# A change to a kernel

A Trainium2 kernel in Tile. Each change is traced through the code before it is run; then its result is given, and at the end why.

## The inputs

From the reference program:

~~~python
D_MODEL = 2048
BATCH = 1
SEQ = 512
DEPTH = 1
D_M = D_MODEL
N_M_HEADS = 8
M_V_DIM = D_M // N_M_HEADS
M_QK_DIM = M_V_DIM // 2
D_QK = N_M_HEADS * M_QK_DIM
D_G = D_MODEL
N_G_HEADS = 8
G_DIM = D_G // N_G_HEADS
D_MIX = D_M + D_G
CHUNK = 128
CONV_W = 4
EPS = 1e-6
COL_SIZES = (D_QK, D_QK, D_M, D_M, D_M, N_M_HEADS, N_M_HEADS, D_G, D_G, D_G)
D_IN = sum(COL_SIZES)
_first_inputs = first_inputs
_narrow_inputs = first_inputs
DEPTH_2 = 2
N_META = 16
D_MIX_2 = D_MODEL
CONV_W_2 = D_MIX_2 // 4
CONV_K = 31
HEAD_DIM = 64
N_HEADS = (D_MIX_2 // 2) // HEAD_DIM
N_KV = 4
GROUP = N_HEADS // N_KV
ATT_W = N_HEADS * HEAD_DIM
KV_W = N_KV * HEAD_DIM
WINDOW = 128
BLOCK = 128
ROT_DIM = HEAD_DIM // 4
ROPE_THETA = 500000.0
LRU_W = D_MIX_2 // 4
LRU_HEADS = 8
LRU_HEAD_DIM = LRU_W // LRU_HEADS
LRU_CONV_K = 4
LRU_C = 8.0
IN_WIDTHS = (CONV_W_2, CONV_W_2, CONV_W_2,
             ATT_W, KV_W, KV_W, ATT_W,
             LRU_W, LRU_W)
IN_TOTAL = sum(IN_WIDTHS)
LN_EPS = 1e-5
def setup_inputs(seed=0):
    out = dict(first_inputs(seed))
    for name, value in second_inputs(seed + 1).items():
        if name != "x":
            out[name + "_2"] = value
    return out
def setup_inputs(seed=0):
    import zlib
    import numpy as np
    out = dict(_drawn_inputs(seed))
    spreads = {}
    factors = {'ln_in_g_2': 2.855,
     'conv_dw_b_2': 8.0,
     'conv_ln_g_2': 52.567,
     'conv_ln_b_2': 53.044,
     'conv_pw_b_2': 38.531,
     'attn_sinks_2': 47.819,
     'lru_conv_b_2': 7.919,
     'lru_ba_2': 196.26,
     'lru_bx_2': 64.0,
     'ln_in_b_2': 3.76}
    for name, (base, spread) in spreads.items():
        noise = np.random.default_rng([zlib.crc32(name.encode()), seed]).standard_normal(out[name].shape)
        drawn = base * np.exp(spread * noise) if base else spread * noise
        out[name] = __import__('jax').numpy.asarray(drawn.astype(out[name].dtype))
    for name, factor in factors.items():
        out[name] = (out[name] * factor).astype(out[name].dtype)
    return out
~~~

## The kernel

This version passes the check below. Parts that the changes do not touch are left out, as marked.

~~~python
import numpy as np
from contextlib import ExitStack
import concourse.bass as bass
import concourse.tile as tile
from concourse import mybir
from concourse._compat import with_exitstack
from concourse.masks import make_identity
F32 = mybir.dt.float32
F32R = mybir.dt.float32r
I32 = mybir.dt.int32
BF16 = mybir.dt.bfloat16
AF = mybir.ActivationFunctionType
ALU = mybir.AluOpType
AX = mybir.AxisListType
PSUM = bass.MemoryType.PSUM
DRAM = bass.MemoryType.DRAM
P = 128
D = 2048
KT = D // P
S = 512
NCH = S // P
NH = 8
NEG = -1e30
META = 16
L2 = S + META
SLOT = L2 + 2
HALF = L2 // 2
PO = 512 - HALF
NSLOT = 62
KB = P + META
VW = 258
ADD, SUB, MUL, MAXOP, MINOP = ALU.add, ALU.subtract, ALU.mult, ALU.max, ALU.min
class Ctx:
    pass
def copy_hi_lo(nc, hi, lo, src):
    a = nc.scalar.copy(hi, src)
    b = nc.vector.tensor_tensor(lo, src, hi.bitcast(F32), op=SUB)
    return a, b
def rsqrt_newton(nc, y, x, tmp, seed):
    nc.vector.tensor_scalar(seed, x.bitcast(I32), -0.5, 1597463007.0, MUL, ADD)
    cur = seed.bitcast(F32)
    for _ in range(3):
        nc.vector.scalar_tensor_tensor(tmp, cur, -0.5, cur, MUL, MUL)
        nc.vector.tensor_tensor(tmp, tmp, x, op=MUL)
        nc.vector.scalar_tensor_tensor(y, tmp, 1.5, cur, ADD, MUL)
        cur = y
def log1p_of_unit(nc, out, e, pool, shape, tag):
    d = pool.tile(shape, F32, tag=tag, name="l1d")
    t = pool.tile(shape, F32, tag=tag, name="l1t")
    nc.vector.tensor_scalar(d, e, 2.0, None, ADD)
    nc.vector.reciprocal(d, d)
    nc.vector.tensor_tensor(t, e, d, op=MUL)
    nc.vector.tensor_tensor(d, t, t, op=MUL)
    nc.vector.tensor_scalar(out, d, 2.0 / 15.0, 2.0 / 13.0, MUL, ADD)
    for n in (11, 9, 7, 5, 3, 1):
        nc.vector.tensor_tensor(out, out, d, op=MUL)
        nc.vector.tensor_scalar(out, out, 2.0 / n, None, ADD)
    nc.vector.tensor_tensor(out, out, t, op=MUL)
class Net:
    def __init__(self, ctx, tc, a):
        self.ctx, self.tc, self.nc, self.a = ctx, tc, tc.nc, a
        nc = self.nc
        self.share, self.turn, self.third, self.wmore = False, 0, 0, None
        self.params, self.raw = {}, [None] * KT
        pool = lambda name, bufs, **k: ctx.enter_context(tc.tile_pool(name=name, bufs=bufs, **k))
        self.const = pool("const", 1)
        self.big = pool("big", NSLOT)
        self.wraw = pool("wraw", 3)
        self.whi = pool("whi", 2)
# ... lines 70 to 74 left out
        self.ident = self.const.tile([P, P], F32, name="ident")
        make_identity(nc, self.ident)
        self.ones = self.const.tile([P, P], F32, name="ones")
        nc.vector.memset(self.ones, 1.0)
    def slot(self, n=L2, dt=F32, name="slot"):
        return self.big.tile([P, n], dt, tag="big", name=name)
    def acc(self):
        return self.pacc.tile([P, 1024], F32, tag="acc", name="acc")
    def bank(self, name="sm"):
        return self.psm.tile([P, 512], F32, tag="sm", name=name)
    def after(self, ins, other):
        self.tc.add_manual_dep(ins.ins, other.ins.name, mybir.DependencyInfo(mybir.DependencyClass.NoSync, mybir.DependencyReason.DATA),
                               reason="slots in order")
    def weights(self, view, more=None):
        nc = self.nc
        n = view.shape[2]
        shape = [P, view.shape[1], n + (more.shape[2] if more is not None else 0)]
        raw = self.wraw.tile(shape, F32, tag="raw", name="raw")
# ... lines 93 to 95 left out
        whi, wlo = self.whi, self.wlo
# ... lines 97 to 100 left out
        hi = whi.tile(shape, F32R, tag="hi", name="whi")
        lo = wlo.tile(shape, F32R, tag="lo", name="wlo")
# ... lines 103 to 105 left out
        eng.tensor_tensor(lo, raw, hi.bitcast(F32), op=SUB)
        return hi, lo
    def mm3(self, outs, wh, wl, xh, xl, first, last):
        mm = self.nc.tensor.matmul
        for o, s in outs:
            mm(o, wh, xh[:, s], start=first, stop=False)
        for o, s in outs:
            mm(o, wh, xl[:, s], start=False, stop=False)
        for o, s in outs:
            mm(o, wl, xh[:, s], start=False, stop=last)
    def stack(self, name, parts, pool=None, rows=None):
        nc = self.nc
        n = sum(int(np.prod(p.shape)) // P for p in parts)
        if rows is None:
            rows = self.const.tile([P, P], F32, tag="stackrows", name=name + "_rows")
        at = 0
        for p in parts:
            k = int(np.prod(p.shape)) // P
            src = p
            if len(p.shape) == 2:
                src = p.rearrange("a b -> (a b)")
            nc.gpsimd.dma_start(rows[at:at + k, :], src.rearrange("(k p) -> k p", p=P))
            at += k
        ps = self.bank()
        nc.tensor.transpose(ps[:, :n], rows[:n, :], self.ident[:n, :n])
        out = (pool or self.const).tile([P, n], F32, name=name)
        nc.vector.tensor_copy(out, ps[:, :n])
        return out
    def bcast_rows(self, cols, n, ps):
        for c in range(n):
            self.nc.tensor.matmul(ps[:, c * P:(c + 1) * P], cols[:, c:c + 1].to_broadcast([P, P]), self.ident,
                                  start=True, stop=True)
        return ps[:, :n * P]
    def block1(self):
        nc, a, tc = self.nc, self.a, self.tc
        with ExitStack() as ctx:
            pool = lambda name, bufs, **k: ctx.enter_context(tc.tile_pool(name=name, bufs=bufs, **k))
            self.w2k = pool("w2k", 5)
            self.w4k = pool("w4k", 4)
            self.sm1 = pool("sm1", 2)
            self.cst1 = pool("cst1", 1)
            self.xT = self.dram.tile([KT, P, S], F32, name="xT")
            self.norm_w = self.stack("nw", [a["norm_w"]], rows=self.slot(P, name="rows"))
            self.cw = self.stack("prmcw", [a["conv_w"]], rows=self.slot(P, name="rows"))
            nc.vector.tensor_scalar(self.cw, self.cw, 0.5, None, MUL)
# ... lines 151 to 155 left out
            self.cb = self.const.tile([P, KT], F32, name="cb")
            nc.vector.tensor_scalar(self.cb, cb, 0.5, None, MUL)
            self.mw4 = self.const.tile([P, KT], F32, name="mw4")
# ... lines 159 to 164 left out
    def load_x(self):
        nc, a = self.nc, self.a
        x = a["x"].rearrange("o t d -> (o t) d")
        ss = self.cst1.tile([P, NCH, 4], F32, name="ss")
# ... lines 169 to 176 left out
        for j in range(4):
            xt = [xts[j, c] for c in range(NCH)]
            for c, t in enumerate(xt):
                junk = self.w2k.tile([P, S], F32, tag="w2k", name="junk")
# ... lines 181 to 197 left out
    def norm_x(self):
        nc = self.nc
        ms = self.cst1.tile([P, NCH], F32, name="ms")
        nc.vector.tensor_reduce(ms, self.ss, AX.X, ADD)
        nc.vector.tensor_scalar(ms, ms, 1.0 / D, 1e-6, MUL, ADD)
        r, tmp, seed = (self.cst1.tile([P, NCH], dt, name=n) for n, dt in (("r", F32), ("rt", F32), ("ri", I32)))
# ... lines 204 to 206 left out
        for k in range(KT):
            xs = self.w2k.tile([P, S], F32, tag="w2k", name="xs")
# ... lines 209 to 212 left out
    def proj1(self, col):
        w = self.a["w_in"][:, col:col + 256].rearrange("(k p) c -> p k c", p=P)
        ps = self.acc()
        for kc in range(KT // 4):
            wh, wl = self.ahead.pop(0) if self.ahead else self.weights(w[:, kc * 4:kc * 4 + 4, :])
            for k4 in range(4):
                k = kc * 4 + k4
                for j in range(2):
                    self.mm3([(ps[:, j * S:(j + 1) * S], slice(0, S))], wh[:, k4, j * P:(j + 1) * P],
                             wl[:, k4, j * P:(j + 1) * P], self.Xh[k], self.Xl[k], k == 0, k == KT - 1)
        return ps
    def proj1_tok(self, col, more=None):
        mm = self.nc.tensor.matmul
# ... lines 226 to 234 left out
        for k0, k1 in zip(bounds, bounds[1:]):
# ... lines 236 to 246 left out
    def gates1(self, gs):
# ... lines 248 to 252 left out
        ps = self.bank("gps")
        for c in range(NCH):
            nc.tensor.transpose(ps[:64, c * P:(c + 1) * P], gt[:, c].rearrange("p a b -> p (a b)"), self.ident)
        bi = c1.tile([NH, 1], F32, name="bi")
        bf = c1.tile([NH, 1], F32, name="bf")
        nc.gpsimd.dma_start(bi, a["b_igate"].rearrange("(h o) -> h o", o=1))
        nc.gpsimd.dma_start(bf, a["b_fgate"].rearrange("(h o) -> h o", o=1))
        tmp = lambda n: self.w2k.tile([NH, S], F32, tag="w2k", name=n)
# ... lines 261 to 275 left out
        m = c1.tile([NH, NCH + 1], F32, name="m")
        nc.vector.memset(m, 0.0)
        sf = c1.tile([NH, NCH], F32, name="sf")
        for c in range(NCH):
            s = slice(c * P, (c + 1) * P)
            L = slice((c + 1) * P - 1, (c + 1) * P)
# ... lines 282 to 291 left out
        ps = self.bank("g4ps")
# ... lines 293 to 295 left out
        self.ga = c1.tile([P, NCH, NH], F32, name="ga")
        nc.vector.tensor_copy(self.ga, pv[:, :, 0:NH])
        self.gx = c1.tile([P, 3, NCH, NH], F32, name="gx")
        for i in range(3):
            nc.scalar.activation(self.gx[:, i], pv[:, :, 32 * (i + 1):32 * (i + 1) + NH], AF.Exp)
        dg = c1.tile([NH, NH, NCH], F32, name="dg")
        nc.vector.tensor_tensor(dg, sf[:, None, :].to_broadcast([NH, NH, NCH]),
                                self.ident[:NH, :NH, None].to_broadcast([NH, NH, NCH]), op=MUL)
        ps = self.bank("sfps")
        nc.tensor.matmul(ps[:, :NH * NCH], self.ones[:NH, :], dg.rearrange("p h c -> p (h c)"), start=True, stop=True)
        self.sfb = c1.tile([P, NH, NCH], F32, name="sfb")
# ... lines 307 to 309 left out
        self.negI = c1.tile([NH, NH], F32R, name="negI")
        nc.vector.tensor_scalar(self.negI, self.ident[:NH, :NH], -1.0, None, MUL)
        self.cmask = c1.tile([P, P], F32, name="cmask")
# ... lines 313 to 315 left out
    def conv_silu(self, ps, ch, scale, rb=None):
        nc = self.nc
        if rb is not None:
            t = self.w2k.tile([P, S], F32, tag="w2k", name="psr")
# ... lines 320 to 322 left out
        acc = self.w2k.tile([P, S], F32, tag="w2k", name="cacc")
# ... lines 324 to 333 left out
    def mlstm_all(self):
        nc = self.nc
        for pair in range(NH // 2):
# ... lines 337 to 345 left out
            for j in range(2):
                h = pair * 2 + j
                vps = self.proj1_tok(2048 + h * 256, 8192 if h == 0 else None)
                va = [self.w4k.tile([P, NCH, VW], F32R, tag="w4k", name=n) for n in ("vh", "vl")]
# ... lines 350 to 364 left out
                for i in range(2):
                    z = zps[:, i * S:(i + 1) * S]
                    th = self.w2k.tile([P, S], F32, tag="w2k", name="thz")
# ... lines 368 to 372 left out
    def mlstm_head(self, h, q, k, va, y):
        nc = self.nc
        mm = nc.tensor.matmul
        w2k = lambda n: self.w2k.tile([P, S], F32, tag="w2k", name=n)
# ... lines 377 to 386 left out
        E = w2k("E")
# ... lines 388 to 392 left out
        Eh, El = (self.w2k.tile([P, S], F32R, tag="w2k", name=n) for n in ("Eh", "El"))
# ... lines 394 to 397 left out
        kh, kl = (self.sm1.tile([P, NCH - 1, P], F32R, tag=n, name=n, bufs=1) for n in ("kh", "kl"))
# ... lines 399 to 402 left out
        num = self.w4k.tile([P, NCH, 257], F32, tag="w4k", name="num")
        vh, vl = va
        C = None
        for c in range(NCH):
# ... lines 407 to 410 left out
            else:
                ips = self.bank("ips")
                self.mm3([(ips[:, :VW], slice(0, VW))], qh[:, C4[c]], ql[:, C4[c]], *Cs, True, True)
                t2 = self.sm1.tile([P, 257], F32, tag="t2", name="t2")
                nc.scalar.activation(t2, ips[:, :257], AF.Copy, scale=self.gx[:, 0, c, h:h + 1])
                nc.vector.tensor_tensor(num[:, c], nps[:, :257], t2, op=ADD)
            if c < NCH - 1:
                dps = self.bank("dps")
                self.mm3([(dps[:, :VW], slice(0, VW))], kh[:, c], kl[:, c], vh[:, c], vl[:, c], True, True)
                Cn = self.sm1.tile([P, VW], F32, tag="C", name="C")
# ... lines 421 to 424 left out
                C = Cn
                Cs = [self.sm1.tile([P, VW], F32R, tag=n, name=n, bufs=1) for n in ("Ch", "Cl")]
                copy_hi_lo(nc, *Cs, C)
        t4 = lambda n, dt=F32: self.tiny.tile([P, NCH], dt, tag=n, name=n)
# ... lines 429 to 433 left out
        for c in range(NCH):
            junk = self.sm1.tile([P, 256], BF16, tag="junk", name="junk", bufs=1)
# ... lines 436 to 447 left out
    def sgu_all(self):
        nc, a = self.nc, self.a
        mm = nc.tensor.matmul
        for h in range(NH):
            ws = self.sm1.tile([P, P], F32, tag="ws", name="ws", bufs=1)
# ... lines 453 to 457 left out
            wsT = self.sm1.tile([P, P], F32, tag="wsT", name="wsT", bufs=1)
            nc.vector.tensor_scalar(wsT, wps[:, :P], 0.5, None, MUL)
            mm(wps[:, P:2 * P], self.ones, wsT, start=True, stop=True)
            bs = self.sm1.tile([P, P], F32, tag="bs", name="bs", bufs=1)
            nc.gpsimd.dma_start(bs, a["b_spatial"][h:h + 1, :].to_broadcast([P, P]))
            nc.vector.tensor_scalar(bs, bs, 0.5, None, MUL)
            add = self.sm1.tile([P, 2, P], F32, tag="add", name="add", bufs=1)
# ... lines 465 to 468 left out
            vg = self.w4k.tile([P, NCH, 256], F32, tag="w4k", name="vg")
            nc.scalar.activation(vg, vps, AF.Gelu_apprx_tanh)
            bn = self.tiny.tile([P, NCH, 6], F32, tag="bn", name="bn")
            mv = self.tiny.tile([P, NCH, 2], F32, tag="mv", name="mv")
# ... lines 473 to 475 left out
            t4 = lambda n, dt=F32: self.tiny.tile([P, NCH], dt, tag=n, name=n)
# ... lines 477 to 479 left out
            for c in range(NCH):
                nc.vector.tensor_scalar(vg[:, c], vg[:, c], mv[:, c, 0:1], r[:, c:c + 1], SUB, MUL)
            ups = self.proj1(8208 + h * 256)
            y = []
            for i in range(2):
                t = self.slot(S, name="yg")
                nc.scalar.activation(t, ups[:, i * S:(i + 1) * S], AF.Gelu_apprx_tanh)
                y.append(t)
            for i in range(2):
                sps = self.bank("svps")
                for c in range(NCH):
                    mm(sps[:, c * P:(c + 1) * P], vg[:, c, i * P:(i + 1) * P], wsT, start=True, stop=True)
                sv = self.w2k.tile([P, S], F32, tag="w2k", name="sv")
                nc.vector.scalar_tensor_tensor(
                    sv.rearrange("p (c t) -> p c t", c=NCH), sps.rearrange("p (c t) -> p c t", c=NCH),
                    self.sgw[:, 2 * h + i:2 * h + i + 1], add[:, i][:, None, :].to_broadcast([P, NCH, P]), MUL, ADD)
                nc.vector.tensor_tensor(y[i], y[i], sv, op=MUL)
            zps = self.proj1(12304 + h * 256)
            for i in range(2):
                z = zps[:, i * S:(i + 1) * S]
                th = self.w2k.tile([P, S], F32, tag="w2k", name="thz")
# ... lines 501 to 504 left out
    def out1(self):
# ... lines 506 to 509 left out
        CG = 4
        def split(k):
            yh, yl = self.slot(S, F32R, "yh"), self.slot(S, F32R, "yl")
            copy_hi_lo(nc, yh, yl, self.y[k])
            return yh, yl
        ahead = []
        for at in range(0, KT, CG):
# ... lines 517 to 545 left out
            for j in range(CG):
# ... lines 547 to 559 left out
                sq, sq2 = (self.w2k.tile([P, S], F32, tag="w2k", name=n) for n in ("sq", "sq2"))
# ... lines 561 to 569 left out
        t = lambda nm, dt=F32: self.tiny.tile([P, n], dt, tag=nm, name=nm)
# ... lines 571 to 581 left out
        for row, col, meta in ((self.A, A, 1.0), (self.B, B, 0.0)):
            nc.gpsimd.memset(row[:, :META], meta)
            self.token_bcast(row[:, META:], col, self.chunks(0, S))
    def raw_split(self, i, z, g, b, t0):
        nc = self.nc
        h, lo = self.slot(SLOT, F32R, "rh"), self.slot(SLOT, F32R, "rl")
# ... lines 588 to 591 left out
        parts = [(slice(L2, L2 + 1), g[:, c]), (slice(L2 + 1, L2 + 2), b[:, c])]
        if t0:
            parts.append((slice(0, t0), self.meta[:, i]))
        for s, src in parts:
            nc.gpsimd.tensor_copy(h[:, s], src)
            nc.gpsimd.tensor_tensor(lo[:, s], src, h[:, s].bitcast(F32), op=SUB)
        self.raw[i] = (h, lo)
# ... lines 599 to 606 left out
        h, lo = self.slot(L2, F32R, "Hh"), self.slot(L2, F32R, "Hl")
# ... lines 608 to 611 left out
    def taken(self, ps):
        t = self.slot(SLOT, name="xr")
        self.nc.scalar.copy(t, ps)
        return t
    def from_raw(self, t):
        nc = self.nc
        x = t[:, :L2]
        nc.vector.tensor_tensor(x, x, self.A, op=MUL)
        nc.vector.scalar_tensor_tensor(x, self.B, t[:, L2:L2 + 1], x, MUL, ADD)
        nc.vector.tensor_scalar(x, x, t[:, L2 + 1:], None, ADD)
        return x
    def chunks(self, t0, t1):
        return [(s, min(s + P, t1)) for s in range(t0, t1, P)]
    def token_sums(self, sums, chunks):
        nc = self.nc
        n, m = len(chunks), len(sums)
        ps = self.bank("stps")
        st = self.tiny.tile([P, m, n], F32, tag="st%d" % (m * n), name="st")
# ... lines 630 to 641 left out
    def variance(self, v, mean, meansq):
        nc = self.nc
        nc.vector.tensor_tensor(v, mean, mean, op=MUL)
        nc.vector.tensor_tensor(v, meansq, v, op=SUB)
        nc.vector.tensor_scalar(v, v, 0.0, None, MAXOP)
    def token_bcast(self, out, col, chunks):
        nc = self.nc
        for b in range(0, len(chunks), NCH):
            part = chunks[b:b + NCH]
            ps = self.bank("bcps")
            at = part[0][0]
            for c, (s, e) in enumerate(part):
                nc.tensor.matmul(ps[:, s - at:e - at], col[:e - s, b + c:b + c + 1].to_broadcast([e - s, P]),
                                 self.ident[:e - s, :e - s], start=True, stop=True)
            w = part[-1][1] - at
            nc.scalar.copy(out[:, at:at + w], ps[:, :w])
    def meta_norm(self):
        nc, a = self.nc, self.a
        t = self.w4k.tile([META, D // 2], F32, tag="w4k", name="mt0")
        t2 = self.w4k.tile([META, D // 2], F32, tag="w4k", name="mt1")
        bn = self.tiny.tile([META, 4, 6], F32, tag="bn", name="mbn")
        mv = self.tiny.tile([META, 2], F32, tag="mv", name="mmv")
# ... lines 664 to 668 left out
        q = lambda nm, dt=F32: self.tiny.tile([META, 1], dt, tag=nm, name=nm)
# ... lines 670 to 672 left out
        ps = self.bank("mtps")
        for i, x in enumerate((t, t2)):
            nc.vector.tensor_scalar(x, x, mv[:, 0:1], r, SUB, MUL)
            for j in range(KT // 2):
                k = i * KT // 2 + j
                nc.tensor.transpose(ps[:, k * META:(k + 1) * META], x[:, j * P:(j + 1) * P], self.ident[:META, :META])
        self.meta = self.const.tile([P, KT, META], F32, name="meta")
        for k in range(KT):
            nc.vector.tensor_scalar(self.meta[:, k], ps[:, k * META:(k + 1) * META], self.lng[:, k:k + 1], None, MUL)
    def block2(self):
        nc, a, tc = self.nc, self.a, self.tc
        with ExitStack() as ctx:
            pool = lambda name, bufs, **k: ctx.enter_context(tc.tile_pool(name=name, bufs=bufs, **k))
            self.c2 = pool("c2", 1)
            self.w2 = pool("w2", 4)
            self.wmore = pool("wmore", 1)
            self.sp = pool("sp", 4)
            self.kp = pool("kp", 2)
            self.s2 = pool("s2", 2)
            c2 = self.c2
            self.cos = c2.tile([P, L2], F32, name="cos")
            self.sin = c2.tile([P, L2], F32, name="sin")
            nc.gpsimd.dma_start(self.cos, a["c_cos"])
            nc.gpsimd.dma_start(self.sin, a["c_sin"])
            self.band = c2.tile([P, 2, KB], F32, name="band")
# ... lines 698 to 702 left out
            self.mband = c2.tile([META, META], F32, name="mband")
# ... lines 704 to 706 left out
            self.own = c2.tile([P, NH], F32, name="own")
# ... lines 708 to 712 left out
            self.rep = c2.tile([META, NH, META], F32, name="rep")
            nc.vector.tensor_copy(self.rep, self.ident[:META, None, :META].to_broadcast([META, NH, META]))
            for l in range(2):
                self.layer(l, l == 1)
    def proj2(self, l, name, col, rows, xh, xl, t0=0, t1=L2, nc_=1):
        nk = rows // P
        w = self.a[name][l][:, col:col + nc_ * P].rearrange("(k p) c -> p k c", p=P)
        n, h = t1 - t0, (t1 - t0) // 4 * 2
        outs, views = [], []
        for _ in range(nc_):
# ... lines 723 to 730 left out
        for kc in range(0, nk, kk):
# ... lines 732 to 737 left out
        return views[0] if nc_ == 1 else views
    def inproj2(self, l, col, t0=0):
        return self.proj2(l, "w_in_2", col, D, self.Hh, self.Hl, t0)
    def W2(self, name="w2"):
        return self.w2.tile([P, L2], F32, tag="w2", name=name)
    def layer_params(self, l):
        nc, a = self.nc, self.a
        A = lambda n: a[n + "_2"][l]
        pa = self.stack("dw%d" % l, [A("conv_dw_w")])
        nc.vector.tensor_scalar(pa, pa, 0.5, None, MUL)
        pb = self.stack("lp%d" % l, [A(n) for n in ("conv_dw_b", "conv_ln_g", "conv_ln_b", "conv_pw_b", "lru_conv_w",
                                              "lru_conv_b", "lru_ba", "lru_bx", "lru_lambda", "ln_post_g",
                                              "ln_post_b")])
        at = 0
        p = {"dw": pa.rearrange("p (j c) -> p j c", c=4)}
        for n, w in (("dwb", 4), ("clg", 4), ("clb", 4), ("pwb", 4), ("lcw", 16), ("lcb", 4), ("ba", 4), ("bx", 4),
                     ("lam", 4), ("pg", 16), ("pb", 16)):
            p[n] = pb[:, at:at + w]
            at += w
        t = lambda n, w: self.const.tile([P, w], F32, name="%s%d" % (n, l))
        nc.vector.tensor_scalar(pb[:, 4:16], pb[:, 4:16], 0.5, None, MUL)
        p["ban"] = t("ban", 4)
        nc.vector.tensor_scalar(p["ban"], p["ba"], -1.0, None, MUL)
        nc.vector.tensor_scalar(p["bx"], p["bx"], 0.5, None, MUL)
        q = lambda n: self.tiny.tile([P, 4], F32, tag=n, name=n)
        ab, e, lp = q("lab"), q("le"), q("llp")
        nc.scalar.activation(ab, p["lam"], AF.Abs)
        nc.scalar.activation(e, ab, AF.Exp, scale=-1.0)
        log1p_of_unit(nc, lp, e, self.tiny, [P, 4], "l1p")
        nc.vector.tensor_scalar(ab, p["lam"], -1.0, 0.0, MUL, MAXOP)
        nc.vector.tensor_tensor(lp, lp, ab, op=ADD)
        p["clp"], p["cln"] = t("clp", 4), t("cln", 4)
        nc.vector.tensor_scalar(p["clp"], lp, 4.0, None, MUL)
        nc.vector.tensor_scalar(p["cln"], lp, -4.0, None, MUL)
        p["sink"], p["sink8"] = t("sink", 16), t("sinkx", 16)
        nc.gpsimd.dma_start(p["sink"], a["attn_sinks_2"][l:l + 1, :].to_broadcast([P, 16]))
        nc.vector.tensor_scalar(p["sink8"], p["sink"], 8.0, None, MUL)
        self.params[l] = p
    def layer(self, l, last):
        nc, a = self.nc, self.a
        t0 = META if last else 0
# ... lines 779 to 783 left out
        raw = lambda col: self.proj2(l, "w_in_2", col, D, [r[0] for r in self.raw], [r[1] for r in self.raw], 0,
                                   SLOT, 2)
# ... lines 786 to 796 left out
        for i in range(12, KT):
            self.normal(i, g, b)
        lx = [self.lru_in(l, i, self.from_raw(x)) for i, x in enumerate(xs)]
        parts = []
        gate = lambda i, col: self.gate(i, self.inproj2(l, col, t0), t0)
        self.values([self.from_raw(v) for v in vs])
        self.share = True
        for g in range(2):
            self.keys(self.inproj2(l, 2560 + g * P))
            qs = []
            for i in range(4):
                qs.append(self.rotary(self.inproj2(l, 1536 + (4 * g + i) * P, t0), t0))
                if g == 0:
                    lx[i] = self.lru_tile(l, i, lx[i])
            if g == 0:
                self.lru_end(lx)
            self.attend(g, qs, last, self.conv_norm(cs, parts) if g else iter(()))
            if g == 0:
                cs = [self.conv31(i, self.inproj2(l, 512 + i * P), self.inproj2(l, i * P)) for i in range(4)]
        for i in (0, 1, 2, 3):
            gate(4 + i, 3072 + i * P)
        if not last:
            self.layer_params(1)
        for i in range(4):
            gate(12 + i, 4608 + i * P)
        for i in (4, 5, 6, 7):
            gate(4 + i, 3072 + i * P)
        self.pointwise(l, *parts, last)
        for i in range(4):
            gate(i, 1024 + i * P)
        self.share = False
        (self.out2_last if last else self.out2)(l)
    def gate(self, i, ps, t0):
        nc = self.nc
        th = self.W2("gth")[:, t0:L2]
        nc.scalar.activation(th, ps, AF.Tanh, scale=0.5)
        nc.vector.scalar_tensor_tensor(th, th, 1.0, ps, ADD, MUL)
        nc.gpsimd.tensor_tensor(self.y[i][:, t0:], self.y[i][:, t0:], th, op=MUL)
    def values(self, vs):
        nc = self.nc
        self.vt = []
        vm = self.W2("vm")[:META]
        for i, vf in enumerate(vs):
            ps, pm = self.bank("vtps"), self.bank("vmps")
            for n in range(NCH):
                nc.tensor.transpose(ps[:, n * P:(n + 1) * P], vf[:, META + n * P:META + (n + 1) * P], self.ident)
            vt = self.slot(S, name="vt")
            nc.vector.tensor_copy(vt, ps)
            self.vt.append(vt)
            nc.tensor.transpose(pm[:META, :P], vf[:, :META], self.ident)
            nc.vector.tensor_copy(vm[:, i * P:(i + 1) * P], pm[:META, :P])
        self.vmeta = []
        for g in range(2):
            ps = self.bank("vrps")
            nc.tensor.matmul(ps[:, :P], self.rep.rearrange("k h q -> k (h q)"), vm[:, g * P:(g + 1) * P],
                             start=True, stop=True)
            t = self.slot(S, name="vmeta")
            nc.vector.tensor_tensor(
                t.rearrange("p (j r d) -> p j r d", j=2, r=4),
                ps[:, :P].rearrange("p (j d) -> p j d", j=2)[:, :, None, :].to_broadcast([P, 2, 4, 64]),
                self.own.rearrange("p (j r) -> p j r", j=2)[:, :, :, None].to_broadcast([P, 2, 4, 64]), op=MUL)
            self.vmeta.append(t)
    def rotated(self, ps, t0):
        nc = self.nc
        t, sh = self.W2("rt")[:, t0:L2], self.W2("rs")[:, t0:L2]
        mask = [8 + i if i < 8 else i - 8 if i < 16 else i for i in range(32)]
        nc.vector.stream_shuffle(sh, ps, mask)
        nc.vector.tensor_tensor(t, ps, self.cos[:, t0:], op=MUL)
        nc.gpsimd.tensor_tensor(sh, sh, self.sin[:, t0:], op=MUL)
        return t, sh
    def rotary(self, ps, t0):
        t, sh = self.rotated(ps, t0)
        q = self.slot(name="q")
        self.nc.gpsimd.tensor_tensor(q[:, t0:], t, sh, op=ADD)
        return q
    def keys(self, ps):
        nc = self.nc
        t, sh = self.rotated(ps, 0)
        k, x = (self.kp.tile([P, NCH, KB], F32, tag="k", name=n) for n in ("k", "kx"))
        blocks, meta = (lambda v: v[:, META:].rearrange("p (n k) -> p n k", n=NCH),
                        lambda v: v[:, None, :META].to_broadcast([P, NCH, META]))
        nc.gpsimd.tensor_tensor(k[:, :, :P], blocks(t), blocks(sh), op=ADD)
        nc.gpsimd.tensor_tensor(k[:, :, P:], meta(t), meta(sh), op=ADD)
        for i in range(2):
            nc.scalar.copy(x[64 - 64 * i:128 - 64 * i], k[64 * i:64 * i + 64])
        self.k = [v.rearrange("p n k -> p (n k)") for v in (k, x)]
    def attend(self, g, qs, last, others):
        nc = self.nc
        mm = nc.tensor.matmul
        ys = [self.slot(name="yatt") for _ in range(4)]
        for n in ([] if last else [-1]) + list(range(NCH)):
            nq = META if n < 0 else P
            c0 = 0 if n < 0 else META + n * P
            ps = self.attend_meta(g, qs) if n < 0 else self.attend_block(g, qs, n)
            for p in range(4):
                (nc.vector.tensor_copy if p % 2 else nc.scalar.copy)(ys[p][:, c0:c0 + nq], ps[:, p * P:p * P + nq])
            if n >= 0:
                next(others, None)
        self.y[4 + 4 * g:8 + 4 * g] = ys
    def attend_meta(self, g, qs):
        nc = self.nc
        mm = nc.tensor.matmul
        t8 = lambda nm: self.s2.tile([P, NH], F32, tag=nm, name=nm)[:META]
        pm = self.s2.tile([P, NH, META], F32, tag="pm", name="pm", bufs=1)[:META]
        pss = [self.bank("smp") for _ in range(2)]
        for p in range(4):
            for i in range(2):
                h = slice(64 * i, 64 * i + 64)
                mm(pss[i][:META, p * META:(p + 1) * META], qs[p][h, :META], self.k[p // 2 ^ i][h, P:KB],
                   start=True, stop=True)
        pm2 = pm.rearrange("q (p i) k -> q p i k", i=2)
        for i in range(2):
            nc.vector.tensor_tensor(pm2[:, :, i], pss[i][:META, :4 * META].rearrange("q (p k) -> q p k", p=4),
                                    self.mband[:, None, :].to_broadcast([META, 4, META]), op=ADD)
        mx, nm, es, den = t8("mx"), t8("nm"), t8("es"), t8("den8")
        nc.vector.tensor_reduce(mx, pm, AX.X, MAXOP)
        self.sink(g, mx, nm, es)
        nc.vector.tensor_tensor(pm, pm, mx[:, :, None].to_broadcast([META, NH, META]), op=SUB)
        nc.scalar.activation(pm, pm, AF.Exp, scale=0.125)
        nc.vector.tensor_reduce(den, pm, AX.X, ADD)
        self.inverse(den, es)
        nc.gpsimd.tensor_tensor(pm, pm, den[:, :, None].to_broadcast([META, NH, META]), op=MUL)
        return self.meta_values(g, pm, True)
    def sink(self, g, mx, nm, es):
        nc, n = self.nc, mx.shape[0]
        hs = slice(g * NH, (g + 1) * NH)
        nc.vector.tensor_tensor(mx, mx, self.pc["sink8"][:n, hs], op=MAXOP)
        nc.vector.tensor_scalar(nm, mx, -0.125, None, MUL)
        nc.vector.tensor_tensor(es, nm, self.pc["sink"][:n, hs], op=ADD)
        nc.scalar.activation(es, es, AF.Exp)
    def inverse(self, den, es):
        nc = self.nc
        nc.vector.tensor_tensor(den, den, es, op=ADD)
        nc.vector.reciprocal(den, den)
        nc.vector.tensor_scalar(den, den, 0.5, None, MUL)
    def meta_values(self, g, pm, stop):
        nc = self.nc
        nq = pm.shape[0]
        tp = self.bank("ptm")
        nc.tensor.transpose(tp[:, :nq], pm.rearrange("q h k -> q (h k)"), self.ident[:nq, :nq])
        ptm = self.s2.tile([P, P], F32, tag="ptm", name="ptm")
        nc.vector.tensor_copy(ptm[:, :nq], tp[:, :nq])
        aps = self.bank("att")
        for p in range(4):
            nc.tensor.matmul(aps[:, p * P:p * P + nq], self.vmeta[g][:, p * P:(p + 1) * P], ptm[:, :nq], start=p == 0,
                             stop=stop, skip_group_check=True)
        return aps
    def attend_block(self, g, qs, n):
        nc = self.nc
        mm = nc.tensor.matmul
        qc = slice(META + n * P, META + (n + 1) * P)
        nh = 1 if n == 0 else 2
        w = P * nh + META
        k0 = KB * max(n - 1, 0)
        mask = self.band.rearrange("p a k -> p (a k)")[:, KB:] if n == 0 else self.band.rearrange("p a k -> p (a k)")[:, :w]
        t8 = lambda nm: self.s2.tile([P, NH], F32, tag=nm, name=nm)
        mx, nm, es, den = t8("mx"), t8("nm"), t8("es"), t8("den8")
        ss = []
        for p in range(4):
            pss = [self.bank("sb")[:, :w] for _ in range(2)]
            for i in range(2):
                h = slice(64 * i, 64 * i + 64)
                mm(pss[i], qs[p][h, qc], self.k[p // 2 ^ i][h, k0:k0 + w], start=True, stop=True)
            t = self.sp.tile([P, 2, 2 * P + META], F32, tag="s", name="s")[:, :, :w]
            for i in range(2):
                nc.vector.tensor_tensor_reduce(out=t[:, i], in0=pss[i], in1=mask, scale=1.0, scalar=-3e38, op0=ADD,
                                               op1=MAXOP, accum_out=mx[:, 2 * p + i:2 * p + i + 1])
            ss.append(t)
        self.sink(g, mx, nm, es)
        for h in range(NH):
            t = ss[h // 2][:, h % 2]
            nc.scalar.activation(t, t, AF.Exp, scale=0.125, bias=nm[:, h:h + 1], accum_out=den[:, h:h + 1])
        self.inverse(den, es)
        pm = self.s2.tile([P, NH, META], F32, tag="pm", name="pm", bufs=1)
        for p in range(4):
            d = den[:, 2 * p:2 * p + 2, None]
            nc.gpsimd.tensor_tensor(pm[:, 2 * p:2 * p + 2], ss[p][:, :, P:KB], d.to_broadcast([P, 2, META]), op=MUL)
        aps = self.meta_values(g, pm, False)
        for p in range(4):
            if p % 2:
                for i in range(2):
                    nc.scalar.activation(ss[p][:, i], ss[p][:, i], AF.Copy, scale=den[:, 2 * p + i:2 * p + i + 1])
            else:
                nc.gpsimd.tensor_tensor(ss[p], ss[p], den[:, 2 * p:2 * p + 2, None].to_broadcast([P, 2, w]), op=MUL)
        for s in range(2):
            for i in range(2):
                tp = self.bank("ptb")
                for j in range(nh):
                    for p in range(2):
                        nc.tensor.transpose(tp[:, (2 * j + p) * P:(2 * j + p + 1) * P],
                                            ss[2 * s + p][:, i, j * KB:j * KB + P], self.ident)
                pt = self.sp.tile([P, S], F32, tag="pt", name="pt", bufs=2)
                (nc.vector.tensor_copy if i else nc.scalar.copy)(pt[:, :2 * nh * P], tp[:, :2 * nh * P])
                out = aps[64 * i:64 * i + 64, 2 * s * P:2 * (s + 1) * P]
                for j in range(nh):
                    kv = (n - nh + 1 + j) * P + s * 64
                    mm(out, self.vt[g][:, kv:kv + 64], pt[:, 2 * j * P:2 * (j + 1) * P], start=False,
                       stop=(j == nh - 1), skip_group_check=True)
        return aps
    def lru_in(self, l, i, ps):
        nc, pc = self.nc, self.pc
        x = self.slot(name="lx")
        w = lambda j: pc["lcw"][:, 4 * j + i:4 * j + i + 1]
        nc.vector.tensor_scalar(x, ps, w(3), pc["lcb"][:, i:i + 1], MUL, ADD)
        for j in (2, 1, 0):
            s = 3 - j
            nc.vector.scalar_tensor_tensor(x[:, s:], ps[:, :L2 - s], w(j), x[:, s:], MUL, ADD)
        return x
    def lru_tile(self, l, i, x):
        nc, a, pc = self.nc, self.a, self.pc
        col = lambda n: pc[n][:, i:i + 1]
        out = []
        for n in ("lru_wa_2", "lru_wx_2"):
            bd = self.s2.tile([P, P], F32, tag="bd" + n, name="bd", bufs=1)
            nc.gpsimd.memset(bd, 0.0)
            for b in range(2):
                nc.gpsimd.dma_start(bd[64 * b:64 * b + 64, 64 * b:64 * b + 64], a[n][l, 2 * i + b])
            out.append(self.halves(bd, x))
        r, t, A = self.slot(name="lr"), self.slot(name="lt"), self.slot(name="la")
        for ps, hs in out[0]:
            nc.scalar.activation(r[:, hs], ps, AF.Relu, scale=-1.0, bias=self.pc["ban"][:, i:i + 1])
            nc.scalar.activation(t[:, hs], ps, AF.Abs, bias=col("ba"))
        nc.scalar.activation(r, r, AF.Exp, scale=-1.0)
        nc.scalar.activation(t, t, AF.Tanh, scale=0.5)
        nc.vector.scalar_tensor_tensor(r, t, 1.0, r, ADD, MUL)
        for ps, hs in out[1]:
            nc.scalar.activation(t[:, hs], ps, AF.Tanh, scale=0.5, bias=col("bx"))
        nc.vector.scalar_tensor_tensor(x, t, 1.0, x, ADD, MUL)
        nc.scalar.activation(A, r, AF.Exp, scale=self.pc["cln"][:, i:i + 1])
        nc.scalar.activation(r, r, AF.Tanh, scale=self.pc["clp"][:, i:i + 1])
        nc.scalar.activation(t, A, AF.Square)
        nc.vector.tensor_scalar(t, t, 1.0, None, ADD)
        self.last = nc.vector.scalar_tensor_tensor(r, r, 1e-30, t, MAXOP, MUL)
        return A, r, x
    def lru_end(self, tiles):
        nc = self.nc
        for A, w, x in tiles:
            s = nc.scalar.activation(w, w, AF.Sqrt)
            self.after(s, self.last)
        for i, (A, w, x) in enumerate(tiles):
            nc.vector.scalar_tensor_tensor(x, x, 0.25, w, MUL, MUL)
            nc.vector.tensor_tensor_scan(w, A, x, 0.0, MUL, ADD)
            self.y[12 + i] = w
    def conv31(self, i, gps, vps):
        nc = self.nc
        th = self.slot(name="cth")
        nc.scalar.activation(th, gps, AF.Tanh, scale=0.5)
        nc.vector.scalar_tensor_tensor(th, th, 1.0, vps, ADD, MUL)
        c = self.slot(name="conv")
        nc.vector.tensor_scalar(c, th, self.pc["dw"][:, 30, i:i + 1], self.pc["dwb"][:, i:i + 1], MUL, ADD)
        for j in range(29, -1, -1):
            s = 30 - j
            nc.vector.scalar_tensor_tensor(c[:, s:], th[:, :L2 - s], self.pc["dw"][:, j, i:i + 1], c[:, s:], MUL, ADD)
        return c
    def halves(self, w, t):
        out = []
        for hs in (slice(0, HALF), slice(HALF, L2)):
            ps = self.bank("half")[:, :HALF]
            self.nc.tensor.matmul(ps, w, t[:, hs], start=True, stop=True)
            out.append((ps, hs))
        return out
    def conv_norm(self, cs, parts):
        nc, pc = self.nc, self.pc
        s, q = self.slot(name="csum"), self.slot(name="csq")
        nc.gpsimd.tensor_tensor(s, cs[0], cs[1], op=ADD)
        nc.gpsimd.tensor_tensor(s, s, cs[2], op=ADD)
        nc.gpsimd.tensor_tensor(s, s, cs[3], op=ADD)
        m = self.halves(self.ones, s)
        yield
        for i, c in enumerate(cs):
            for ps, hs in m:
                nc.vector.scalar_tensor_tensor(c[:, hs], ps, -1.0 / 512, c[:, hs], MUL, ADD)
            if i == 0:
                nc.scalar.activation(q, c, AF.Square)
            else:
                t = self.slot(name="csq")
                nc.scalar.activation(t, c, AF.Square)
                nc.gpsimd.tensor_tensor(q, q, t, op=ADD)
        for ps, hs in self.halves(self.ones, q):
            nc.vector.tensor_scalar(s[:, hs], ps, 1.0 / 512, 1e-5, MUL, ADD)
        yield
        r, tmp = self.slot(name="crs"), self.slot(name="ctm")
        rsqrt_newton(nc, r, s, tmp, q.bitcast(I32))
        hs, ls = [], []
        for i, c in enumerate(cs):
            nc.gpsimd.tensor_tensor(c, c, r, op=MUL)
            nc.vector.tensor_scalar(c, c, pc["clg"][:, i:i + 1], pc["clb"][:, i:i + 1], MUL, ADD)
            th = self.slot(name="ct")
            nc.scalar.activation(th, c, AF.Tanh)
            nc.vector.scalar_tensor_tensor(c, th, 1.0, c, ADD, MUL)
            h, lo = self.slot(L2, F32R, "ch"), self.slot(L2, F32R, "cl")
            copy_hi_lo(nc, h, lo, c)
            hs.append(h)
            ls.append(lo)
        parts += [hs, ls]
    def pointwise(self, l, hs, ls, last):
        nc, a, pc = self.nc, self.a, self.pc
        t0 = META if last else 0
        for ct in range(2):
            wh, wl = self.weights(a["conv_pw_w_2"][l][:, ct * 256:(ct + 1) * 256].rearrange("(k p) c -> p k c", p=P))
            for j in range(2):
                i = 2 * ct + j
                ps = self.acc()
                if last:
                    outs, view = [(ps[:, 0:S], slice(META, L2))], ps[:, 0:S]
                else:
                    outs = [(ps[:, PO:512], slice(0, HALF)), (ps[:, 512:512 + HALF], slice(HALF, L2))]
                    view = ps[:, PO:PO + L2]
                for k in range(4):
                    self.mm3(outs, wh[:, k, j * P:(j + 1) * P], wl[:, k, j * P:(j + 1) * P], hs[k], ls[k], k == 0, k == 3)
                self.y[i] = self.slot(name="yc")
                nc.scalar.activation(self.y[i][:, t0:], view, AF.Identity, scale=0.5, bias=pc["pwb"][:, i:i + 1])
    def split_y(self, ts):
        nc = self.nc
        yh, yl, prev = [], [], None
        for k in range(KT):
            h = self.slot(L2, F32R, "y2h")
            lo = (self.slot(L2, F32R, "y2l") if k < KT - 3 else
                  (self.kp if k < KT - 1 else self.sp).tile([P, L2], F32R, tag="k" if k < KT - 1 else "s", name="y2l"))
            first, then = copy_hi_lo(nc, h[:, ts], lo[:, ts], self.y[k][:, ts])
            if prev is not None:
                self.after(first, prev)
            prev = then
            yh.append(h)
            yl.append(lo)
        self.y = None
        return yh, yl
    def out2(self, l):
        nc, pc = self.nc, self.pc
        alpha = 4.0 ** 0.25
        yh, yl = self.split_y(slice(0, L2))
        s1, s2, cab = (self.sp.tile([P, L2], F32, tag="s", name=n) for n in ("sum1", "sum2", "cab"))
        for i in range(KT):
# ... lines 1130 to 1134 left out
            if i == 0:
                for ps, hs in self.halves(self.ones, z):
                    nc.vector.tensor_scalar(cab[:, hs], ps, 1.0 / P, None, MUL)
            nc.vector.tensor_tensor(z, z, cab, op=SUB)
            if i == 0:
                nc.gpsimd.tensor_copy(s1, z)
# ... lines 1141 to 1149 left out
        q = lambda nm, dt=F32: self.tiny.tile([P, len(ch)], dt, tag=nm + "5", name=nm)
# ... lines 1151 to 1158 left out
    def out2_last(self, l):
        nc, a = self.nc, self.a
        mm = nc.tensor.matmul
# ... lines 1162 to 1187 left out
        bn = self.s2.tile([P, NCH, 4, 6], F32, tag="fbn", name="fbn", bufs=1)
        for j, cs in ((0, (0, 1, 2, 3)), (3, (0, 1)), (1, (0, 1, 2, 3)), (2, (0, 1, 2, 3)), (3, (2, 3))):
# ... lines 1190 to 1210 left out
    def out_tokens(self, cs, z, bn, g, b):
        nc, out = self.nc, self.a["out"]
        n = len(cs)
        t = lambda nm, dt=F32: self.tiny.tile([P, n], dt, tag=nm + "f", name=nm)
        mv = self.tiny.tile([P, n, 2], F32, tag="mvf", name="mvf")
# ... lines 1216 to 1235 left out
def tile_net(ctx, tc, args, stage=99):
    net = Net(ctx, tc, args)
    net.block1()
    net.block2()
def _tables():
    half = 8
    inv = (np.float32(500000.0) ** (-np.arange(half, dtype=np.float32) / np.float32(half))).astype(np.float32)
    ang = np.arange(L2, dtype=np.float32)[:, None] * inv[None, :]
    c, s = np.cos(ang).T, np.sin(ang).T
    cos, sin = np.ones((64, L2), np.float32), np.zeros((64, L2), np.float32)
    cos[:half], cos[half:2 * half] = c, c
    sin[:half], sin[half:2 * half] = -s, s
    return {"c_cos": np.concatenate([cos, cos]), "c_sin": np.concatenate([sin, sin])}
_INS = ["x", "norm_w", "w_in", "conv_w", "conv_b", "b_igate", "b_fgate", "mlstm_norm_w", "sgu_norm_w", "sgu_norm_b",
# ... lines 1250 to 1253 left out
def kernel(**inputs):
# ... lines 1255 to 1260 left out
    for n, v in values.items():
        arrays[f"in_{n}_dram"] = v
        args[n] = nc.dram_tensor(f"in_{n}_dram", v.shape, mybir.dt.from_np(v.dtype), kind="ExternalInput").ap()
    args["out"] = nc.dram_tensor("out_0_dram", (1, S, D), F32, kind="ExternalOutput").ap()
# ... lines 1265 to 1269 left out
~~~

## The check

Each version is built for the chip and then run in the instruction-level simulator with its race detector on. The run must end, and the outputs must be finite and agree with the reference within bounds. A version can fail by a data race, a semaphore race, a deadlock, NaN or inf, wrong values, a read of memory that it has not written, or a refusal by the build. The simulator fills memory that was never written with NaN and refuses most reads of bytes that still belong to an earlier tile. Tile gives a tile its slot at its first write; tiles of one tag take their slots in the order in which the code first writes them, while other ready work may be reordered; a deadlock over slots is found when the kernel is built.

## Change 1, to the kernel above

~~~diff
--- before.py
+++ after.py
@@ -26,7 +26,7 @@
 SLOT = L2 + 2
 HALF = L2 // 2
 PO = 512 - HALF
-NSLOT = 62
+NSLOT = 60
 KB = P + META
 VW = 258
 ADD, SUB, MUL, MAXOP, MINOP = ALU.add, ALU.subtract, ALU.mult, ALU.max, ALU.min
@@ -144,6 +144,7 @@
             self.w4k = pool("w4k", 4)
             self.sm1 = pool("sm1", 2)
             self.cst1 = pool("cst1", 1)
+            self.more1 = pool("more1", 2)
             self.xT = self.dram.tile([KT, P, S], F32, name="xT")
             self.norm_w = self.stack("nw", [a["norm_w"]], rows=self.slot(P, name="rows"))
             self.cw = self.stack("prmcw", [a["conv_w"]], rows=self.slot(P, name="rows"))
@@ -482,7 +483,7 @@
             ups = self.proj1(8208 + h * 256)
             y = []
             for i in range(2):
-                t = self.slot(S, name="yg")
+                t = self.more1.tile([P, S], F32, tag="yg", name="yg") if h == NH - 1 else self.slot(S, name="yg")
                 nc.scalar.activation(t, ups[:, i * S:(i + 1) * S], AF.Gelu_apprx_tanh)
                 y.append(t)
             for i in range(2):
@@ -687,7 +688,7 @@
             self.w2 = pool("w2", 4)
             self.wmore = pool("wmore", 1)
             self.sp = pool("sp", 4)
-            self.kp = pool("kp", 2)
+            self.kp = pool("kp", 4)
             self.s2 = pool("s2", 2)
             c2 = self.c2
             self.cos = c2.tile([P, L2], F32, name="cos")
@@ -865,21 +866,34 @@
         nc.gpsimd.tensor_tensor(sh, sh, self.sin[:, t0:], op=MUL)
         return t, sh
     def rotary(self, ps, t0):
+        nc = self.nc
         t, sh = self.rotated(ps, t0)
-        q = self.slot(name="q")
-        self.nc.gpsimd.tensor_tensor(q[:, t0:], t, sh, op=ADD)
-        return q
+        nc.gpsimd.tensor_tensor(t, t, sh, op=ADD)
+        qs = [self.slot(L2, F32R, "q") for _ in range(2)]
+        lower, upper = slice(0, 64), slice(64, P)
+        for q, a, b in zip(qs, (lower, upper), (upper, lower)):
+            nc.scalar.copy(q[a, t0:], t[a])
+            nc.vector.tensor_tensor(q[b, t0:], t[a], q[a, t0:].bitcast(F32), op=SUB)
+        return qs
     def keys(self, ps):
         nc = self.nc
         t, sh = self.rotated(ps, 0)
-        k, x = (self.kp.tile([P, NCH, KB], F32, tag="k", name=n) for n in ("k", "kx"))
+        nc.gpsimd.tensor_tensor(t, t, sh, op=ADD)
         blocks, meta = (lambda v: v[:, META:].rearrange("p (n k) -> p n k", n=NCH),
-                        lambda v: v[:, None, :META].to_broadcast([P, NCH, META]))
-        nc.gpsimd.tensor_tensor(k[:, :, :P], blocks(t), blocks(sh), op=ADD)
-        nc.gpsimd.tensor_tensor(k[:, :, P:], meta(t), meta(sh), op=ADD)
-        for i in range(2):
-            nc.scalar.copy(x[64 - 64 * i:128 - 64 * i], k[64 * i:64 * i + 64])
-        self.k = [v.rearrange("p n k -> p (n k)") for v in (k, x)]
+                        lambda v: v[:, None, :META].to_broadcast([v.shape[0], NCH, META]))
+        self.k = []
+        for s in range(2):
+            src = t[64 * s:64 * s + 64]
+            hi, lo = (self.kp.tile([P, NCH, KB], F32R, tag="k", name=n) for n in ("kh", "kl"))
+            for i in range(2):
+                h, l = hi[64 * i:64 * i + 64], lo[64 * i:64 * i + 64]
+                for cs, view in ((slice(0, P), blocks), (slice(P, KB), meta)):
+                    nc.scalar.copy(h[:, :, cs], view(src))
+                    nc.vector.tensor_tensor(l[:, :, cs], view(src), h[:, :, cs].bitcast(F32), op=SUB)
+            self.k.append([v.rearrange("p n k -> p (n k)") for v in (hi, lo)])
+    def scores(self, ps, qs, p, i, qc, kc):
+        for j, k in enumerate(self.k[p // 2]):
+            self.nc.tensor.matmul(ps, qs[p][i][:, qc], k[:, kc], start=j == 0, stop=j == 1)
     def attend(self, g, qs, last, others):
         nc = self.nc
         mm = nc.tensor.matmul
@@ -901,9 +915,7 @@
         pss = [self.bank("smp") for _ in range(2)]
         for p in range(4):
             for i in range(2):
-                h = slice(64 * i, 64 * i + 64)
-                mm(pss[i][:META, p * META:(p + 1) * META], qs[p][h, :META], self.k[p // 2 ^ i][h, P:KB],
-                   start=True, stop=True)
+                self.scores(pss[i][:META, p * META:(p + 1) * META], qs, p, i, slice(0, META), slice(P, KB))
         pm2 = pm.rearrange("q (p i) k -> q p i k", i=2)
         for i in range(2):
             nc.vector.tensor_tensor(pm2[:, :, i], pss[i][:META, :4 * META].rearrange("q (p k) -> q p k", p=4),
@@ -955,8 +967,7 @@
         for p in range(4):
             pss = [self.bank("sb")[:, :w] for _ in range(2)]
             for i in range(2):
-                h = slice(64 * i, 64 * i + 64)
-                mm(pss[i], qs[p][h, qc], self.k[p // 2 ^ i][h, k0:k0 + w], start=True, stop=True)
+                self.scores(pss[i], qs, p, i, qc, slice(k0, k0 + w))
             t = self.sp.tile([P, 2, 2 * P + META], F32, tag="s", name="s")[:, :, :w]
             for i in range(2):
                 nc.vector.tensor_tensor_reduce(out=t[:, i], in0=pss[i], in1=mask, scale=1.0, scalar=-3e38, op0=ADD,
@@ -1111,7 +1122,7 @@
         yh, yl, prev = [], [], None
         for k in range(KT):
             h = self.slot(L2, F32R, "y2h")
-            lo = (self.slot(L2, F32R, "y2l") if k < KT - 3 else
+            lo = (self.slot(L2, F32R, "y2l") if k < KT - 5 else
                   (self.kp if k < KT - 1 else self.sp).tile([P, L2], F32R, tag="k" if k < KT - 1 else "s", name="y2l"))
             first, then = copy_hi_lo(nc, h[:, ts], lo[:, ts], self.y[k][:, ts])
             if prev is not None:
~~~

### Trace

1. The hunks, in order.
- `NSLOT` 62 to 60: two fewer slots of tag "big".
- New pool `more1` (2 bufs) inside `block1`.
- `sgu_all`: for h = 7 the two `yg` tiles come from `more1`, [128, 512] fp32.
- `kp` goes from 2 to 4 bufs (tag "k").
- `rotary`: the sum goes in place into `t` (tag "w2"); two F32R "big" slots per call; new ScalarE copies and VectorE subtracts across partition halves.
- `keys`: the sum goes in place into `t`; four F32R tiles of tag "k"; new copies and subtracts on halves; new helper `scores` with two matmuls per group.
- `attend_meta` and `attend_block`: `scores` replaces the single matmul; banks "smp" and "sb".
- `split_y`: `lo` for k = 11..14 comes from `kp` (before: 13, 14); k = 15 from `sp`.

2. `rotary`, by hand. For the first tile, a = 0:64, b = 64:128:
`nc.scalar.copy(q[a, t0:], t[a])` has one input and writes partitions 0..63.
`nc.vector.tensor_tensor(q[b, t0:], t[a], q[a, t0:].bitcast(F32), op=SUB)` reads two inputs that both start at partition 0 and writes at 64.
For the second tile both inputs start at 64 and the output at 0. Do the inputs start on the same partition? Both are sliced by `a`, so yes. The compiler rule on the page "VectorE: DVE Perf Modes" of the Trainium skill compares the SBUF inputs, so an output on the other half does not fall under it. `t` is already `[:, t0:L2]`, so widths match: 528 in layer 0, 512 in layer 1. Tile 0 holds [hi; lo] of head 2p and tile 1 holds [lo; hi] of head 2p+1.

3. `keys`, by hand. `src = t[64 * s:64 * s + 64]`, `h, l = hi[64 * i:64 * i + 64], lo[64 * i:64 * i + 64]`, and the new instruction is
`nc.vector.tensor_tensor(l[:, :, cs], view(src), h[:, :, cs].bitcast(F32), op=SUB)`.
`src` is a slice of a `w2` tile and `h` is a slice of a `kp` tile. Both pools are SBUF.
- s=0, i=0: in0 starts at 0, in1 at 0.
- s=0, i=1: in0 starts at 0, in1 at 64.
- s=1, i=0: in0 starts at 64, in1 at 0.
- s=1, i=1: in0 starts at 64, in1 at 64.
The views `blocks` and `meta` change free dimensions only, so the start partitions stay as listed. Is a `tensor_tensor` with SBUF inputs at 0 and 64 legal? The Trainium skill, page "VectorE: DVE Perf Modes", states that the compiler back end compares the start partitions of the SBUF inputs of `tensor_tensor` and refuses the instruction with NCC_IBIR297 when they differ. The exemption named there concerns a pointer scalar in PSUM on other instructions, and neither input here is in PSUM. The same page warns that such an instruction can hang with a later VectorE instruction. Tile adds waits against that hang, but a wait does not alter the operands. The earlier code crossed halves only with the single-input `nc.scalar.copy(x[64 - 64 * i:128 - 64 * i], k[64 * i:64 * i + 64])`. Two of four (s, i) pairs, times two column ranges, give four refused instructions per call, with two calls per layer and two layers. Finding: the build refuses these instructions.

4. Values in `scores`. `qs[p][i][:, qc]` is the stationary operand with K = 128, and `k[:, kc]` is the moving one. With j=0 the keys are [khi; khi] and with j=1 they are [klo; klo]. The two matmuls sum to (qhi+qlo)·(khi+klo), whichever half holds hi. Which kv head is used? The old index `self.k[p // 2 ^ i][h]` gave kv head p//2 of the pair for either i: p=0, i=1 read `x[64:128]`, which is `k[0:64]`. The new `self.k[p // 2]` is `src` for s = p//2. For p=0,1 that is s=0 and for p=2,3 it is s=1, in agreement with the old mapping.

5. PSUM flags. In `attend_block` each `pss[i]` is its own bank, with start on j=0 and stop on j=1. The width w is 144 for n=0 and 272 for n=1..3, at most 512. For n=3, k0 = 288 and the range ends at 560, within 576. In `attend_meta` four groups share bank `pss[i]` at columns p·16. The Trainium skill, page "PSUM — Partial Sum Buffer", says a first matmul clears the written bits of the whole bank in its quadrants but leaves the data, and that matmuls complete in program order. Group p's two matmuls stand next to each other in the code, and group p+1 starts after p's stop. If Tile issues them in that order, no open group loses its bits. Both operands are F32R, written by `scalar.copy` and `tensor_tensor` under that dtype. Moving widths are 16, 144 and 272. On further width rules for float32r the Trainium skill does not say.

6. Unwritten reads. In the last layer `q[:, :16]` is never written. `attend` skips n = -1 there, and `qc` starts at 16, so those columns stay unread. All 128 partitions and 4×144 columns of `hi` and `lo` are written by the i and cs loops before `scores` reads them.

7. Tag "k". `keys` takes 4 tiles of 4 slots. At g=1 the next four need the slots of g=0, which are freed once `attend(0, ...)` has issued its last score matmul, and that matmul does not depend on `keys` of g=1. In `split_y`, k = 11, 12, 13, 14 take four "k" tiles of 528×4 = 2112 B in slots of 576×4 = 2304 B. The count equals `bufs`, and all keys are dead by then.

8. Tag "big". In `split_y` the demand is 16 `h` plus 11 `lo`, against 16 plus 13 before. That is two fewer tiles for two fewer slots. During attention the q tiles rise from 4 to 8 while the pool loses 2, so six more free slots are needed there. The holders printed at g=0 include `vt` 2, `vmeta` 2, 12 LRU tiles, 8 q and 4 `ys`. The lines that fix how many `raw`, `Hh` and `Hl` tiles are live are left out (`layer`, `normal`), so the peak cannot be formed. A slot deadlock remains possible but is not shown. In block 1 `more1` takes two `yg` tiles off "big", which balances the loss if the peak lies at or after h = 7. Those tiles are read in `out1`, whose call site is left out.

9. Space. "big" loses 2 slots of at least 530×4 = 2120 B, about 4240 B. Block 1 gains 2×2048 = 4096 B, a net fall. Block 2 gains 2×2304 = 4608 B, a net rise of a few hundred bytes. The full total cannot be formed, since several pools are left out. An overflow would also be a refusal at build.

10. Neighbours and tag "w2". `t` is now held until the last copy and subtract read it, and `sh` is freed after the GpSimd add. With 4 bufs and two tiles per call, the next call proceeds on the other two slots. The removed GpSimd adds carried no manual dependency. The cross-engine order between the add, the copy and the subtract is tracked through the tiles.

11. Weighing. The arithmetic, the head mapping, the PSUM groups and the "k" slots close on printed lines. The slot peak of step 8 and the space of step 9 are open possibilities. The fault of step 3 depends on no schedule: for (s, i) = (0, 1) and (1, 0) the VectorE subtract has SBUF inputs starting at partitions 0 and 64. It ranks above the possible deadlock. The forecast is that the build refuses the kernel at the `tensor_tensor` in `keys`.

Verdict before the run: the build refuses it (chance of passing: 17 in 100).

### Result

The version deadlocked.

~~~text
DeadlockException: Deadlock detected!
Tile lp1_rows_18839 (needed by I-18840, InstDMACopy from kernel.py::127) is waiting for a slot of tag 'stackrows' of pool 'const' (bufs=1); all of that tag's slots are held by dw1_rows_18832.
Tile bd_23673 (needed by I-23674, InstMemset from kernel.py::1022) is waiting for a slot of tag 'bdlru_wa_2' of pool 's2' (bufs=1); all of that tag's slots are held by bd_23566.
Tile bd_23681 (needed by I-23682, InstMemset from kernel.py::1022) is waiting for a slot of tag 'bdlru_wx_2' of pool 's2' (bufs=1); all of that tag's slots are held by bd_23574.
Tile csq_18083 (needed by I-18084, InstActivation from kernel.py::1084) is waiting for a slot of tag 'big' of pool 'big' (bufs=60); all of that tag's slots are held by Hh_14262, Hh_14270, Hh_14278, Hh_14504, Hh_14512, Hh_14520, Hh_14528, Hh_14536, Hh_14766, Hh_14774, Hh_14782, Hh_14790, Hh_14802, Hh_14810, Hh_14818, Hh_14826, Hl_14263, Hl_14271, Hl_14279, Hl_14505, Hl_14513, Hl_14521, Hl_14529, Hl_14537, Hl_14767, Hl_14775, Hl_14783, Hl_14791, Hl_14803, Hl_14811, Hl_14819, Hl_14827, conv_16387, conv_16640, conv_16893, conv_17146, csq_17955, csum_17954, lr_15169, lr_15324, lr_15479, lr_15634, q [cut]
Tile whi_19975 (needed by I-19977, InstTensorCopy from kernel.py::103) is waiting for a slot of tag 'hi' of pool 'whi' (bufs=2); all of that tag's slots are held by whi_19800, whi_19860.
Tile raw_20145 (needed by I-20146, InstDMACopy from kernel.py::93) is waiting for a slot of tag 'raw' (without tag= or offset=, a tile's tag is its name) of pool 'wraw' (bufs=3); all of that tag's slots are held by raw_19973, raw_20032, raw_20086.
Tile whi_20088 (needed by I-20090, InstTensorCopy from kernel.py::103) is waiting for a slot of tag 'hi' of pool 'wmore' (bufs=1); all of that tag's slots are held by whi_19921.
If the tiles on a line above must be live at the same time, raise bufs= for their tag or give some of them another tag.
[cut]
~~~

## Trying a fix

`csq_18083`, the local `t` in `conv_norm`, waits for `big` (bufs=60). Its printed holders are 32 `Hh`/`Hl`, 4 `conv`, 4 `lr`, `csum` and `csq_17955`; the list is cut inside `q`. By the code the rest are likely 8 `q`, 8 `yatt`, 1 `vt` and 1 `vmeta`, which makes 60. The `q` tiles stay until block n=3. The banks of blocks 2 and 3 share tag `sm` and follow those of `halves(self.ones, q)`, which needs this square. The two slots per call in `rotary`, with `NSLOT = 60`, set it off: 61 are needed. A repair can take one tile off `big`; the short-lived square fits `w2`, idle during `attend`. The split start partitions of step 3 are mended too, by reading the already written half.

~~~diff
--- before.py
+++ after.py
@@ -886,9 +886,10 @@
             src = t[64 * s:64 * s + 64]
             hi, lo = (self.kp.tile([P, NCH, KB], F32R, tag="k", name=n) for n in ("kh", "kl"))
-            for i in range(2):
+            same = hi[64 * s:64 * s + 64]
+            for i in (s, 1 - s):
                 h, l = hi[64 * i:64 * i + 64], lo[64 * i:64 * i + 64]
                 for cs, view in ((slice(0, P), blocks), (slice(P, KB), meta)):
                     nc.scalar.copy(h[:, :, cs], view(src))
-                    nc.vector.tensor_tensor(l[:, :, cs], view(src), h[:, :, cs].bitcast(F32), op=SUB)
+                    nc.vector.tensor_tensor(l[:, :, cs], view(src), same[:, :, cs].bitcast(F32), op=SUB)
             self.k.append([v.rearrange("p n k -> p (n k)") for v in (hi, lo)])
     def scores(self, ps, qs, p, i, qc, kc):
@@ -1081,5 +1082,5 @@
                 nc.scalar.activation(q, c, AF.Square)
             else:
-                t = self.slot(name="csq")
+                t = self.W2("csqt")
                 nc.scalar.activation(t, c, AF.Square)
                 nc.gpsimd.tensor_tensor(q, q, t, op=ADD)
~~~

The second segment of `conv_norm` now needs exactly 60 `big` slots, so its banks can be written and block n=3 can release the eight `q` tiles before `crs` and `ctm` take slots. The square's `w2` slot is free after its GpSimd add and precedes those of the gates. In `keys`, both subtract inputs start together. No pool grows. The zero margin, left-out holders and the unseen space total remain the risks, but the printed counts favour a pass. Chance of passing: 77 in 100.

The patched version passed the check.

The run confirms that the two edits together pass; the patched version was not run on a chip. The patch cures the fault: the squares for i = 1 to 3 take `w2` slots, and the overlap with `attend` stays. By the count it leaves no slot of `big` free at that point; the count rests in part on holders that the message cuts. By the same count, raising `NSLOT` to 61 would supply the missing slot; it was not run, and its space is unseen. The `keys` edit was not tested alone, so its need is not proven.

## Why change 1 failed

The check's rule decides this: a tile takes its slot at its first write, and tiles of one tag are first written in code order. Banks of one tag therefore pass a wait for a `big` slot on to later attention blocks, even though those blocks need no new `big` slot themselves.

Before the change the same interleave held 4 `q` tiles, so by the same count 56 of 62 slots were taken where the further square was due, and 6 were free.

On a chip. The build stops while the instructions are being ordered, so no program exists and nothing reaches a chip.

The trace in hindsight. Step 8 saw that "six more free slots are needed", but listed holders for g=0 and stopped at "the peak cannot be formed". Step 7 looked at g=1 for tag "k"; no step counted tag "big" there, where `self.conv_norm(cs, parts) if g` runs inside `attend`. The `Hh`/`Hl` count was likely derivable: `inproj2` passes both over D rows, 16 each, and the gates after attention still call it.

Step 3 quoted the skill page correctly, but the first run stopped at the slots and the patched version no longer has the split start partitions. Neither run tests whether the build refuses them. Step 11's "It ranks above the possible deadlock" assumed an order without checking: the slot deadlock is found while the kernel is built, and it was met first. The arithmetic of steps 5, 7 and 9 holds on recount.

To carry over. When a change shrinks a pool or makes more tiles of its tag live at once, count the live tiles at every point where a slot is taken, also by interleaved work (a generator stepped inside a loop), and check whether the releasing instructions wait behind it on another tag's write order. Rank such a slot deadlock ahead of a refusal by the compiler back end.
